# A change to a kernel

A Trainium2 kernel in Tile for eight cores. Each change is traced through the code before it is run; then its result is given, and at the end why.

## The inputs

From the reference program:

~~~python
D_MODEL = 1024
BATCH = 1
SEQ = 1024
DEPTH = 1
ATT_HEADS = 8
HEAD_DIM = 64
ATT_WIDTH = ATT_HEADS * HEAD_DIM
CONV_GROUPS = 8
CONV_WIDTH = D_MODEL - ATT_WIDTH
CONV_K = 3
FFN_CONV_K = 3
D_FF = 2816
Q_BLOCK = 128
RMS_EPS = 1e-6
IN_COLS = 3 * ATT_WIDTH + 3 * CONV_WIDTH + 2 * D_MODEL
IN_SPLITS = (ATT_WIDTH, 2 * ATT_WIDTH, 3 * ATT_WIDTH,
             3 * ATT_WIDTH + CONV_WIDTH, 3 * ATT_WIDTH + 2 * CONV_WIDTH,
             3 * ATT_WIDTH + 3 * CONV_WIDTH, 3 * ATT_WIDTH + 3 * CONV_WIDTH + D_MODEL)
kernel_name = "hybrid_stickbreak_shortconv_convffn"
_drawn_inputs = setup_float32
def setup_float32(seed: int = 0) -> dict:
    key = jax.random.key(0)
    ks = jax.random.split(key, 14)
    f32 = jnp.float32
    def nrm(k, shape, fan_in):
        return jax.random.normal(k, shape, f32) * (fan_in ** -0.5)
    def gain(k):
        return 1.0 + 0.05 * jax.random.normal(k, (DEPTH, D_MODEL), f32)
    return {
        "x": jax.random.normal(ks[0], (BATCH, SEQ, D_MODEL), f32),
        "norm_mix_pre": gain(ks[1]),
        "w_in": nrm(ks[2], (DEPTH, D_MODEL, IN_COLS), D_MODEL),
        "conv_mix_w": nrm(ks[3], (DEPTH, CONV_K, CONV_WIDTH), CONV_K),
        "w_att_branch": nrm(ks[4], (DEPTH, ATT_WIDTH, D_MODEL), ATT_WIDTH),
        "w_conv_branch": nrm(ks[5], (DEPTH, CONV_WIDTH, D_MODEL), CONV_WIDTH),
        "w_out": nrm(ks[6], (DEPTH, D_MODEL, D_MODEL), D_MODEL),
        "norm_mix_post": gain(ks[7]),
        "norm_ffn_pre": gain(ks[8]),
        "w_up": nrm(ks[9], (DEPTH, D_MODEL, 2 * D_FF), D_MODEL),
        "conv_ffn_w": nrm(ks[10], (DEPTH, FFN_CONV_K, 2 * D_FF), FFN_CONV_K),
        "w_down": nrm(ks[11], (DEPTH, D_FF, D_MODEL), D_FF),
        "norm_ffn_post": gain(ks[12]),
    }
def setup_float32(seed=0):
    import zlib
    import numpy as np
    out = dict(_drawn_inputs(seed))
    spreads = {}
    factors = {}
    for name, (base, spread) in spreads.items():
        noise = np.random.default_rng([zlib.crc32(name.encode()), seed]).standard_normal(out[name].shape)
        drawn = base * np.exp(spread * noise) if base else spread * noise
        out[name] = __import__('jax').numpy.asarray(drawn.astype(out[name].dtype))
    for name, factor in factors.items():
        out[name] = (out[name] * factor).astype(out[name].dtype)
    return out
def setup_inputs():
    return {k: jnp.asarray(v).astype(jnp.bfloat16) for k, v in setup_float32(0).items()}
~~~

## The kernel

This version passes the check below.

~~~python
import numpy as np
import concourse.bass as bass
from concourse import mybir
from concourse import masks
from concourse.libnrt import PhysicalAddress, get_dma_mask_from_physical, logical_to_physical_core_id
from concourse.replica_groups import get_hbm_peer
dt = mybir.dt
BF = dt.bfloat16
F32 = dt.float32
AF = mybir.ActivationFunctionType
ALU = mybir.AluOpType
ENG = mybir.EngineType
GROUPS = [list(range(8))]
EPS = 1e-6
NB = 66
def input_shard_spec():
    return {"conv_mix_w": (None, None, ("core_a", "core_b", "hbm")), "w_down": (None, "hbm", None)}
def overlap(ap2d, col0, n, stride, width):
    part = list(ap2d.ap)[0]
    return bass.AP(ap2d.tensor, ap2d.offset + col0, [list(part), [stride, n], [1, width]])
def kernel(tc, ins, outs):
    with tc.manual_schedule(engines={ENG.Pool, ENG.SP}):
        body(tc, ins, outs)
def body(tc, ins, outs):
    nc = tc.nc
    x, w_in, w_up, w_down = ins["x"], ins["w_in"], ins["w_up"], ins["w_down"]
    out = outs[0]
    V, S, T, G = nc.vector, nc.scalar, nc.tensor, nc.gpsimd
    pid = nc.sync.partition_id()
    maskdram = nc.inline_tensor(
        np.array([[0.0] * 2 + [1.0] * 2] + [[1.0] * 4] * 7, dtype=np.float32), name="halo_mask")
    def after(later, earlier):
        tc.add_manual_dep(
            later.ins, earlier.ins.name,
            mybir.DependencyInfo(mybir.DependencyClass.Sync, mybir.DependencyReason.DATA),
            reason="pace the weight stream")
    def behind(later, earlier):
        tc.add_manual_dep(
            later.ins, earlier.ins.name,
            mybir.DependencyInfo(mybir.DependencyClass.NoSync, mybir.DependencyReason.DATA),
            reason="issue order")
        return later
    loads = []
    def wload(o, i, lag=4):
        d = nc.sync.dma_start(out=o, in_=i)
        if len(loads) >= lag:
            after(d, loads[-lag])
        loads.append(d)
        return d
    with tc.sbuf_pool(name="keep", bufs=1) as keep, tc.sbuf_pool(name="big", bufs=1) as big, \
            tc.psum_pool(name="ps", bufs=1) as ps:
        def bank(tag, bufs, dtype=F32, cols=512):
            return ps.tile([128, cols], dtype, tag=tag, bufs=bufs, name=tag)
        mm = lambda dtype=F32, cols=512: bank("mm", 2, dtype, cols)
        cur = [0]
        def at(off, shape, dtype, name):
            n = int(np.prod(shape[1:])) * (4 if dtype == F32 else 2)
            cur[0] = off + (n + 31) // 32 * 32
            return big.tile(shape, dtype, name=name, offset=off)
        nxt = lambda shape, dtype, name: at(cur[0], shape, dtype, name)
        R0, R1, R2 = 0, 16384, 32768
        hall = [[at(R0 + 8192 * h + 4096 * q, [128, 8, 4, 64], BF, f"hall{h}{q}") for q in range(2)] for h in range(2)]
        cur[0] = R1
        wT = [nxt([128, 8, 128], BF, f"wT{i}") for i in range(5)]
        xo = nxt([128, 1024], BF, "xo")
        xn = nxt([128, 1024], BF, "xn")
        hmine = [[nxt([128, 4, 64], BF, f"hmine{h}{q}") for q in range(2)] for h in range(2)]
        cur[0] = R2
        wac = nxt([128, 8, 1024], BF, "wac")
        wo = nxt([128, 8, 1024], BF, "wo")
        wu = [nxt([128, 2, 8, 256 if j < 5 else 128], BF, f"wu{j}") for j in range(6)]
        wd = [nxt([128, 1024], BF, f"wd{j}") for j in range(11)]
        R4 = cur[0]
        qz = nxt([128, 1024], BF, "qz")
        kz = nxt([128, 1024], BF, "kz")
        vcb = nxt([128, 1024], BF, "vcb")
        vtok = nxt([128, 8, 128], BF, "vtok")
        cv = nxt([128, 1024], BF, "cv")
        ut = nxt([128, 1026], BF, "ut")
        es = [nxt([128, 512], F32, f"e{i}") for i in range(3)]
        sps = [nxt([128, 512], BF, f"sp{i}") for i in range(3)]
        ws = [nxt([128, 512], BF, f"w{i}") for i in range(3)]
        tss = [nxt([128, 512], BF, f"ts{i}") for i in range(2)]
        ident = keep.tile([128, 128], BF, name="ident")
        onesm = keep.tile([128, 128], BF, name="onesm")
        onesm4 = keep.tile([128, 128], BF, name="onesm4")
        g_postB = keep.tile([128, 8, NB], BF, name="g_postB")
        g_ffnB = keep.tile([128, 8, NB], BF, name="g_ffnB")
        pairm = keep.tile([128, 128], F32, name="pairm")
        vecs = keep.tile([128, 160], F32, name="vecs")
        epsc = keep.tile([128, 1], F32, name="epsc")
        xT = keep.tile([128, 2, 8, NB], BF, name="xT")
        x1T = keep.tile([128, 2, 8, NB], BF, name="x1T")
        h2 = [keep.tile([128, 2, 8, NB], BF, name=f"h2_{h}") for h in range(2)]
        frecv = [keep.tile([128, 512], BF, name=f"frecv{h}") for h in range(2)]
        x1tok = [keep.tile([128, 512], BF, name=f"x1tok{h}") for h in range(2)]
        g_fpost = keep.tile([128, 512], BF, name="g_fpost")
        oc = keep.tile([128, 1026], BF, name="oc")
        gs = keep.tile([128, 2, 1026], BF, name="gs")
        ocin = [keep.tile([128, 8, NB], BF, name=f"ocin{h}") for h in range(2)]
        gsin = [keep.tile([128, 2, 8, NB], BF, name=f"gsin{h}") for h in range(2)]
        ntri = keep.tile([128, 128], BF, name="ntri")
        nones = keep.tile([128, 128], BF, name="nones")
        m01 = keep.tile([128, 128], BF, name="m01")
        mneg = keep.tile([128, 128], BF, name="mneg")
        s1 = keep.tile([90, 128], BF, name="s1")
        s3 = keep.tile([3, 128], BF, name="s3")
        cmix = keep.tile([128, 3], F32, name="cmix")
        hm4 = keep.tile([4, 1], F32, name="hm4")
        xh = keep.tile([4, 1024], BF, name="xh")
        ssq = keep.tile([128, 2], F32, name="ssq")
        rstd = keep.tile([128, 1], F32, name="rstd")
        s0 = keep.tile([8, 128], BF, name="s0")
        g_pre = keep.tile([128, 8], F32, name="g_pre")
        g_post = vecs[:, 8:16]
        g_ffn = vecs[:, 16:24]
        def cw(i, c):
            o = 24 + 33 * (c // 11) + 11 * i + c % 11
            return vecs[:, o:o + 1]
        apid = S.partition_id()
        nc.sync.dma_start(out=xo[0:64, :], in_=x[0, bass.ds(pid * 64, 64), :])
        S.dma_start(out=xo[64:128, :], in_=x[0, bass.ds(apid * 64 + 512, 64), :])
        S.preload_act_table_set("natural_log_exp_and_others")
        V.memset(s3[:], 0.0)
        V.memset(s1[:], 0.0)
        g8 = lambda nm: ins[nm][0].rearrange("(a b) -> a b", b=128)
        nc.sync.dma_start(out=s0[:], in_=g8("norm_mix_pre"))
        def win(t, half, c0, n):
            src = w_in[0].rearrange("(k p) c -> p k c", p=128)
            return wload(wT[t][:, :, half: half + n], src[:, :, bass.ds(c0, n)], lag=6)
        win(0, 0, pid * 64, 64)
        win(0, 64, pid * 64 + 512, 64)
        win(1, 0, pid * 64 + 1024, 64)
        win(1, 64, pid * 64 + 1536, 64)
        pb = pid % 2
        with tc.collective(replica_groups=GROUPS, shared_outs=[t[:] for hh in hall for t in hh], sems=4, stream="h") as cc:
            masks.make_identity(nc, ident[:])
            V.memset(epsc[:], EPS)
            V.memset(onesm[:], 1.0 / 1024)
            V.memset(onesm4[:], 1.0 / 4096)
            masks.make_lower_triangular(nc, ntri[:], val=-1.0, diag=True)
            G.memset(nones[:], -1.0)
            G.memset(m01[:], 1.0)
            G.affine_select(out=m01[:], in_=m01[:], pattern=[[1, 128]], compare_op=ALU.is_gt,
                            fill=0.0, base=0, channel_multiplier=-1)
            G.memset(mneg[:], 0.0)
            G.affine_select(out=mneg[:], in_=mneg[:], pattern=[[1, 128]], compare_op=ALU.is_gt,
                            fill=-1e30, base=0, channel_multiplier=-1)
            V.memset(oc[:, 0:2], 0.0)
            V.memset(ut[:, 0:2], 0.0)
            V.memset(qz[64:128, :], 0.0)
            V.memset(kz[64:128, :], 0.0)
            V.memset(vtok[:, :, 64:128], 0.0)
            V.memset(gs[:, :, 0:2], 0.0)
            pv0 = bank("av", 2, BF, 1024)
            T.transpose(pv0[:, 0:8], s0[:], ident[0:8, 0:8])
            V.tensor_copy(g_pre[:], pv0[:, 0:8])
            for h in range(2):
                R = slice(64 * h, 64 * h + 64)
                S.activation(xn[R, 0:512], xo[R, 0:512], AF.Square, accum_out=ssq[R, 0:1])
                V.scalar_tensor_tensor(xn[R, 512:1024], xo[R, 512:1024], 1.0, xo[R, 512:1024], op0=ALU.mult, op1=ALU.mult,
                                       accum_out=ssq[R, 1:2])
                V.tensor_tensor(rstd[R], ssq[R, 0:1], ssq[R, 1:2], op=ALU.add)
                S.activation(rstd[R], rstd[R], AF.Ln, bias=epsc[R], scale=1.0 / 1024)
                S.activation(rstd[R], rstd[R], AF.Exp, scale=-0.5)
                V.tensor_scalar(xn[R], xo[R], rstd[R], None, op0=ALU.mult)
                pt = mm(BF, 512)
                for k in range(8):
                    T.transpose(pt[:, k * 64:(k + 1) * 64], xn[R, k * 128:(k + 1) * 128], ident[R, R])
                for q in range(2):
                    hm = V.tensor_tensor(hmine[h][q][:], pt[:, 256 * q:256 * q + 256].rearrange("p (k t) -> p k t", t=64),
                                         g_pre[:, 4 * q:4 * q + 4].unsqueeze(2).to_broadcast([128, 4, 64]), op=ALU.mult)
                    inc = cc.remote_dma_broadcast_einops(
                        hall[h][q][:].rearrange("p r k t -> p r (k t)"), hmine[h][q][:].rearrange("p k t -> p (k t)"),
                        remote_sem=cc.sems[2 * h + q], repeat="R p f -> S p R f")
            for h in range(2):
                for q in range(2):
                    cc.wait_inc(cc.sems[2 * h + q], inc, acquire=[hall[h][q][:]])
        scratch = bank("av", 2)
        for _ in range(10):
            T.matmul(scratch[:, 0:256], hmine[0][0][:, 0:2, :].rearrange("p a b -> p (a b)"),
                     hmine[0][0][:].rearrange("p a b -> p (a b)"), start=True, stop=True)
        def small_vectors():
            pv = mm(BF, 1024)
            T.transpose(pv[:, 0:90], s1[:], ident[0:90, 0:90])
            T.transpose(pv[:, 156:159], s3[:], ident[0:3, 0:3])
            d = V.tensor_copy(vecs[:, 0:90], pv[:, 0:90])
            tc.add_manual_dep(d.ins, hm.ins.name, mybir.DependencyInfo(
                mybir.DependencyClass.NoSync, mybir.DependencyReason.DATA), reason="behind the first norm")
            V.tensor_copy(cmix[:], pv[:, 156:159])
            V.tensor_scalar(g_postB[:], g_post.unsqueeze(2).to_broadcast([128, 8, NB]), 0.5, None, op0=ALU.mult)
            V.tensor_copy(g_ffnB[:], g_ffn.unsqueeze(2).to_broadcast([128, 8, NB]))
        d = win(2, 0, pid * 64 + 2048, 64)
        after(d, hm)
        win(2, 64, pid * 64 + 2560, 64)
        win(3, 0, pid * 128 + 3072, 128)
        win(4, 0, pid * 128 + 4096, 128)
        nc.sync.dma_start(out=xh[0:2, :], in_=x[0, bass.ds((pid * 64 + 1022) % 1024, 2), :])
        nc.sync.dma_start(out=xh[2:4, :], in_=x[0, bass.ds(pid * 64 + 510, 2), :])
        nc.sync.dma_start(out=hm4[:], in_=maskdram[bass.ds(pid, 1), :].rearrange("a b -> b a"))
        nc.sync.dma_start(out=s1[8:16, :], in_=g8("norm_mix_post"))
        nc.sync.dma_start(out=s1[16:24, :], in_=g8("norm_ffn_pre"))
        nc.sync.dma_start(out=s3[:, 64:128], in_=ins["conv_mix_w"][0, :, :])
        cfw = ins["conv_ffn_w"][0].rearrange("i (c b) -> i c b", b=128)
        for part in range(2):
            for i in range(3):
                c0 = 24 + 33 * part + 11 * i
                nc.sync.dma_start(out=s1[c0:c0 + 11, :], in_=cfw[i, bass.ds(pb * 11 + 22 * part, 11), :])
        for r in range(0, 8, 2):
            wload(wac[0:64, r:r + 2, :], ins["w_att_branch"][0].rearrange("(r c) n -> c r n", c=64)[:, r:r + 2, :])
            wload(wac[64:128, r:r + 2, :], ins["w_conv_branch"][0].rearrange("(r c) n -> c r n", c=64)[:, r:r + 2, :])
        for b in range(2):
            wload(g_fpost[64 * b:64 * b + 64, :],
                  ins["norm_ffn_post"][0:1, 512 * b:512 * b + 512].to_broadcast([64, 512]))
        for k in range(8):
            wload(wo[:, k, :], ins["w_out"][0].rearrange("(k p) n -> p k n", p=128)[:, k, :])
        upv = w_up[0].rearrange("(k p) c -> p k c", p=128)
        for j in range(6):
            n = 256 if j < 5 else 128
            for part in range(2):
                for kk in range(0, 8, 4):
                    wload(wu[j][:, part, kk:kk + 4], upv[:, kk:kk + 4, bass.ds(pb * 1408 + 2816 * part + 256 * j, n)])
        for j in range(11):
            wload(wd[j][:], w_down[0, 128 * j:128 * (j + 1), :])
        def proj(t, h):
            p = mm()
            for k in range(8):
                T.matmul(p[:].rearrange("p (r t) -> p r t", t=64), wT[t][:, k, :], hall[h][k // 4][:, :, k % 4, :],
                         start=(k == 0), stop=(k == 7))
            return p
        cnt = {"e": 0, "sp": 0, "w": 0, "ts": 0}
        def rot(lst, key):
            cnt[key] += 1
            return lst[(cnt[key] - 1) % len(lst)]
        gate_ops = []
        def gates(h):
            for gi in range(2):
                p = proj(3 + gi, h)
                g = S.activation(gs[:, gi, 2 + 512 * h: 514 + 512 * h], p[:], AF.Tanh, scale=0.5)
                behind(g, gate_set)
                gate_ops.append(g)
        def exchange_gates(h):
            with tc.collective(replica_groups=GROUPS, shared_outs=[gsin[h][:]], sems=1, stream=f"g{h}") as cc:
                inc = 0
                for gi in range(2):
                    inc += cc.remote_dma_broadcast_einops(
                        gsin[h][:, gi], overlap(gs[:, gi], 512 * h, 8, 64, NB),
                        remote_sem=cc.sems[0], rearrange="R p S f -> S p R f")
                cc.wait_inc(cc.sems[0], inc, acquire=[gsin[h][:]])
        def exchange_heads(h):
            with tc.collective(replica_groups=GROUPS, shared_outs=[ocin[h][:]], sems=1, stream=f"o{h}") as cc:
                inc = cc.remote_dma_broadcast_einops(
                    ocin[h][:], overlap(oc[:], 512 * h, 8, 64, NB),
                    remote_sem=cc.sems[0], rearrange="R p S f -> S p R f")
                cc.wait_inc(cc.sems[0], inc, acquire=[ocin[h][:]])
        L, H = slice(0, 64), slice(64, 128)
        def qkv(h):
            t0 = 512 * h
            c = slice(t0, t0 + 512)
            p = proj(0, h)
            S.mul(qz[L, c], p[L, :], 0.125)
            V.tensor_copy(kz[L, c], p[H, :])
            p = proj(1, h)
            V.tensor_copy(vcb[:, c], p[:])
            pvt = mm(BF, 512)
            for j in range(4):
                T.transpose(pvt[:, j * 64:(j + 1) * 64], vcb[L, t0 + 128 * j: t0 + 128 * (j + 1)], ident[0:64, 0:64])
            V.tensor_copy(vtok[:, 4 * h:4 * h + 4, 0:64], pvt[:, 0:256].rearrange("p (j d) -> p j d", d=64))
        last_exp = [None]
        rs_set, rs_ops, gelus = [], [], []
        def table_set(name, *earlier):
            d = S.preload_act_table_set(name)
            for e in earlier:
                behind(d, e)
            return d
        def attention(h):
            t0 = 512 * h
            top = 4 * h + 3
            av = bank("av", 2)
            prev = None
            for i in range(top, -1, -1):
                c0 = max(0, 128 * (i - 4 * h))
                diag = i >= 4 * h
                n = 512 - c0
                cs = slice(c0, 512)
                ki = kz[:, 128 * i:128 * (i + 1)]
                qi = qz[:, t0 + c0: t0 + 512]
                z = bank("z", 2)
                T.matmul(z[:, cs], ki, qi, start=True, stop=True)
                e = rot(es, "e")
                S.activation(e[:, cs], z[:, cs], AF.Exp)
                S.activation(e[:, cs], e[:, cs], AF.Ln, bias=1.0)
                sp = rot(sps, "sp")
                V.scalar_tensor_tensor(sp[:, cs], e[:, cs], 40.0, z[:, cs], op0=ALU.min, op1=ALU.max)
                if diag:
                    V.tensor_tensor(sp[:, c0:c0 + 128], sp[:, c0:c0 + 128], m01[:], op=ALU.mult)
                P = bank("P", 2)
                T.matmul(P[:, cs], ki, qi, start=True, stop=False)
                if diag:
                    T.matmul(P[:, c0:c0 + 128], ident[:], mneg[:], start=False, stop=False)
                if prev is not None:
                    pc = max(0, 128 * (i + 1 - 4 * h))
                    T.matmul(P[:, pc:512], nones[:], prev[:, pc:512], start=False, stop=False)
                T.matmul(P[:, cs], ntri[:], sp[:, cs], start=False, stop=True)
                w = rot(ws, "w")
                last_exp[0] = S.activation(w[:, cs], P[:, cs], AF.Exp)
                vi = vtok[:, i, :]
                if diag:
                    T.matmul(av[:, c0:c0 + 128], vi, w[:, c0:c0 + 128], start=(i == top), stop=False)
                    if n > 128:
                        T.matmul(av[:, c0 + 128:512], vi, w[:, c0 + 128:512], start=False, stop=(i == 0))
                else:
                    T.matmul(av[:], vi, w[:], start=False, stop=(i == 0))
                if i > 0:
                    if prev is None:
                        prev = sp
                    else:
                        nt = rot(tss, "ts")
                        pc = max(0, 128 * (i + 1 - 4 * h))
                        V.tensor_tensor(nt[:, pc:512], prev[:, pc:512], sp[:, pc:512], op=ALU.add)
                        if pc > c0:
                            V.tensor_copy(nt[:, c0:pc], sp[:, c0:pc])
                        prev = nt
            V.tensor_copy(oc[0:64, 2 + t0:2 + t0 + 512], av[0:64, :])
        def conv(h):
            t0 = 512 * h
            p = proj(2, h)
            c = cv[H, t0:t0 + 512]
            V.tensor_copy(c, p[0:64, :])
            V.tensor_tensor(ut[H, 2 + t0:514 + t0], p[H, :], c, op=ALU.mult)
            V.tensor_scalar(c, ut[H, t0:t0 + 512], cmix[H, 0:1], None, op0=ALU.mult)
            V.scalar_tensor_tensor(c, ut[H, t0 + 1:t0 + 513], cmix[H, 1:2], c, op0=ALU.mult, op1=ALU.add)
            V.scalar_tensor_tensor(c, ut[H, t0 + 2:t0 + 514], cmix[H, 2:3], c, op0=ALU.mult, op1=ALU.add)
            V.tensor_tensor(oc[H, 2 + t0:514 + t0], c, vcb[H, t0:t0 + 512], op=ALU.mult)
        def residual():
            behind(V.tensor_scalar(xh[:], xh[:], hm4[:], None, op0=ALU.mult), last_exp[0])
            pr = mm(BF, 1024)
            for k in range(8):
                T.transpose(pr[:, k * 128:(k + 1) * 128], xo[:, k * 128:(k + 1) * 128], ident[:])
            V.tensor_copy(xT[:, :, :, 2:NB], pr[:].rearrange("p (k h t) -> p h k t", h=2, t=64))
            pr2 = mm(BF, 1024)
            for k in range(8):
                T.transpose(pr2[:, k * 4:(k + 1) * 4], xh[:, k * 128:(k + 1) * 128], ident[0:4, 0:4])
            V.tensor_copy(xT[:, :, :, 0:2], pr2[:, 0:32].rearrange("p (k h t) -> p h k t", h=2, t=2))
        def newton_rsqrt(ms, n):
            v, y, t = [keep.tile([128, NB], F32, name=f"rs{i}", tag=f"rs{i}", bufs=1)[:, 0:n] for i in range(3)]
            V.tensor_scalar(v, ms, EPS, None, op0=ALU.add)
            V.tensor_scalar(y.bitcast(dt.int32), v.bitcast(dt.int32), -0.5, 1597463007.0, op0=ALU.mult, op1=ALU.add)
            for _ in range(3):
                V.scalar_tensor_tensor(t, v, -0.5, y, op0=ALU.mult, op1=ALU.mult)
                V.tensor_tensor(t, t, y, op=ALU.mult)
                V.scalar_tensor_tensor(y, t, 1.5, y, op0=ALU.add, op1=ALU.mult)
            return y
        def rsqrt(ms, n, scale=1.0):
            r = keep.tile([128, NB], F32, name="r", tag="r", bufs=4)[:, 0:n]
            behind(S.activation(r, ms, AF.Ln, bias=epsc[:], scale=scale), rs_set[-1])
            rs_ops.append(S.activation(r, r, AF.Exp, scale=-0.5))
            return r
        def mid(h):
            mg = keep.tile([128, 8, NB], BF, name=f"mg{h}")
            for b in range(2):
                ya, yc = bank("z", 2), bank("P", 2)
                for c in range(4):
                    ct = 4 * b + c
                    for r in range(8):
                        T.matmul(ya[:, c * NB:(c + 1) * NB], wac[0:64, r, ct * 128:(ct + 1) * 128], ocin[h][0:64, r, :],
                                 start=(r == 0), stop=(r == 7))
                        T.matmul(yc[:, c * NB:(c + 1) * NB], wac[64:128, r, ct * 128:(ct + 1) * 128], ocin[h][64:128, r, :],
                                 start=(r == 0), stop=(r == 7))
                v3 = lambda p: p[:, 0:4 * NB].rearrange("p (c t) -> p c t", t=NB)
                t1 = keep.tile([128, 4, NB], BF, name="t1", tag="t1", bufs=2)
                t2 = keep.tile([128, 4, NB], BF, name="t2", tag="t2", bufs=2)
                for gi, (t, y) in enumerate(((t1, ya), (t2, yc))):
                    V.scalar_tensor_tensor(t[:], gsin[h][:, gi, 4 * b:4 * b + 4, :], 1.0, v3(y), op0=ALU.add, op1=ALU.mult)
                V.tensor_tensor(mg[:, 4 * b:4 * b + 4, :], t1[:], t2[:], op=ALU.add)
            ms = bank("av", 2)
            m2 = [bank("z", 2), bank("P", 2)]
            for kb in range(2):
                for b in range(2):
                    for c in range(4):
                        ct = 4 * b + c
                        for k in range(4 * kb, 4 * kb + 4):
                            T.matmul(m2[b][:, c * NB:(c + 1) * NB], wo[:, k, ct * 128:(ct + 1) * 128], mg[:, k, :],
                                     start=(k == 0 and c == 0), stop=(k == 7 and c == 3))
            m2g = keep.tile([128, 8, NB], F32, name="m2g", tag="m2g", bufs=1)
            for b in range(2):
                sq = keep.tile([128, 4 * NB], BF, name="sq", tag="sq", bufs=2)
                S.activation(sq[:], m2[b][:, 0:4 * NB], AF.Square)
                V.tensor_tensor(m2g[:, 4 * b:4 * b + 4, :], m2[b][:, 0:4 * NB].rearrange("p (c t) -> p c t", t=NB),
                                g_postB[:, 4 * b:4 * b + 4, :], op=ALU.mult)
                for c in range(4):
                    T.matmul(ms[:, 0:NB], onesm4[:], sq[:, c * NB:(c + 1) * NB],
                             start=(b == 0 and c == 0), stop=(b == 1 and c == 3))
            r1 = rsqrt(ms[:, 0:NB], NB)
            ms2 = bank("av", 2)
            x1h = x1T[:, h]
            for b in range(2):
                a = keep.tile([128, 4, NB], BF, name="aa", tag="aa", bufs=2)
                cs = slice(4 * b, 4 * b + 4)
                V.tensor_tensor(a[:], m2g[:, cs, :], r1.unsqueeze(1).to_broadcast([128, 4, NB]), op=ALU.mult)
                V.tensor_tensor(x1h[:, cs, :], a[:], xT[:, h, cs, :], op=ALU.add)
                sq = keep.tile([128, 4, NB], BF, name="sq", tag="sq", bufs=2)
                S.activation(sq[:], x1h[:, cs, :], AF.Square)
                for c in range(4):
                    T.matmul(ms2[:, 0:NB], onesm[:], sq[:, c, :],
                             start=(b == 0 and c == 0), stop=(b == 1 and c == 3))
            r2 = rsqrt(ms2[:, 0:NB], NB)
            hg = keep.tile([128, 8, NB], BF, name="hg", tag="hg", bufs=1)
            V.tensor_tensor(hg[:], x1h, g_ffnB[:], op=ALU.mult)
            V.tensor_tensor(h2[h][:, 0], hg[:], r2.unsqueeze(1).to_broadcast([128, 8, NB]), op=ALU.mult)
        def to_pair(dst, src, name):
            with tc.collective(replica_groups=GROUPS, shared_outs=[dst], sems=1, stream=name) as cc:
                for arm in tc.SwitchCoreId([ENG.Pool], n=128):
                    peer = get_hbm_peer(arm.pa)
                    cc.remote_dma(dst, src, remote_sem=cc.sems[0], pid=peer.peer_pid,
                                  routing_id=peer.peer_routing_id, dma_engine_mask=peer.peer_dma_mask)
                cc.wait_inc(cc.sems[0], 16, acquire=[dst], expected_ns=1500)
        qkv(0)
        attention(0)
        qkv(1)
        small_vectors()
        attention(1)
        gate_set = table_set("exp_and_others", last_exp[0])
        conv(0)
        exchange_heads(0)
        conv(1)
        gates(0)
        exchange_gates(0)
        exchange_heads(1)
        gates(1)
        exchange_gates(1)
        rs_set.append(table_set("natural_log_exp_and_others", *gate_ops))
        V.tensor_tensor(pairm[:, 0:64], ident[:, 0:64], ident[:, 64:128], op=ALU.add)
        V.tensor_scalar(pairm[:, 64:128], pairm[:, 0:64], 1.0 / 1024, None, op0=ALU.mult)
        V.tensor_copy(pairm[:, 0:64], pairm[:, 64:128])
        residual()
        mid(0)
        to_pair(h2[0][:, 1], h2[0][:, 0], "h2a")
        mid(1)
        to_pair(h2[1][:, 1], h2[1][:, 0], "h2b")
        gelu_set = table_set("gelu_apprx_tanh_and_others", *rs_ops)
        cur[0] = R4
        pT = [nxt([128, 11, 2, 64], BF, f"pT{h}") for h in range(2)]
        t0s = [nxt([128, 2, 64], F32, f"t0_{i}") for i in range(22)]
        gls = [nxt([128, 2, 64], BF, f"gl{i}") for i in range(4)]
        yos = [nxt([128, 512], BF, f"yo{h}") for h in range(2)]
        yts = [nxt([128, 512], F32, f"yt{h}") for h in range(2)]
        fsend = [nxt([128, 512], BF, f"fsend{h}") for h in range(2)]
        fj = nxt([128, 512], BF, "fj")
        yall = [at(R0 + 8192 * h, [128, 8, 512], BF, f"yall{h}") for h in range(2)]
        for h in range(2):
            G.memset(yall[h][:], 0.0)
        tags = [("mm", 2), ("z", 2), ("P", 2)]
        c2 = {"u": 0, "t": 0, "g": 0}
        def up(j, h):
            tag, bufs = tags[c2["u"] % 3]
            c2["u"] += 1
            p = bank(tag, bufs)
            ts = []
            for part in (1, 0):
                u = p[:, part * 2 * NB: (part + 1) * 2 * NB].rearrange("p (s t) -> p s t", t=NB)
                for k in range(8):
                    T.matmul(u, wu[j // 2][:, part, k, (j % 2) * 128:(j % 2) * 128 + 128],
                             h2[h][:, :, k, :], start=(k == 0), stop=(k == 7))
            for part in (1, 0):
                ct = 11 * part + j
                u = p[:, part * 2 * NB: (part + 1) * 2 * NB].rearrange("p (s t) -> p s t", t=NB)
                t0 = t0s[c2["t"] % 22][:]
                c2["t"] += 1
                S.activation(t0, u[:, :, 0:64], AF.Copy, scale=cw(0, ct))
                V.scalar_tensor_tensor(t0, u[:, :, 1:65], cw(1, ct), t0, op0=ALU.mult, op1=ALU.add)
                V.scalar_tensor_tensor(t0, u[:, :, 2:66], cw(2, ct), t0, op0=ALU.mult, op1=ALU.add)
                ts.append(t0)
            gl = gls[c2["g"] % 4][:]
            c2["g"] += 1
            gelus.append(behind(S.activation(gl, ts[0], AF.Gelu_apprx_tanh), gelu_set))
            V.tensor_tensor(pT[h][:, j], gl, ts[1], op=ALU.mult)
        def tokens(h):
            px = mm(BF, 512)
            for k in range(8):
                b = k // 4
                T.transpose(px[64 * b:64 * b + 64, 128 * (k % 4):128 * (k % 4) + 128], x1T[:, h, k, 2:NB], ident[:])
            V.tensor_copy(x1tok[h][:], px[:])
        def down(h):
            fp, f = bank("av", 2), bank("av", 2)
            for slot, acc in ((1, fp), (0, f)):
                for j in range(11):
                    for b in range(2):
                        if slot == 0 and j == 9 and b == 0:
                            T.matmul(f[:], ident[:], frecv[h][:], start=False, stop=False)
                        T.matmul(acc[64 * b:64 * b + 64, :], pT[h][:, j, slot], wd[j][:, 512 * b:512 * (b + 1)],
                                 start=(j == 0), stop=(j == 10))
                if slot == 1:
                    S.copy(fsend[h][:, 0:256], fp[:, 0:256])
                    V.tensor_copy(fsend[h][:, 256:512], fp[:, 256:512])
                    to_pair(frecv[h][:], fsend[h][:], f"f{h}")
            fs = keep.tile([128, 1], F32, name=f"fs{h}")
            S.activation(fj[:], f[:], AF.Square, accum_out=fs[:])
            V.tensor_tensor(yts[h][:], f[:], g_fpost[:], op=ALU.mult)
            pm = mm()
            T.matmul(pm[:, 0:1], pairm[:], fs[:], start=True, stop=True)
            fr = rsqrt(pm[:, 0:1], 1) if h == 1 else newton_rsqrt(pm[:, 0:1], 1)
            V.scalar_tensor_tensor(yos[h][:], yts[h][:], fr, x1tok[h][:], op0=ALU.mult, op1=ALU.add)
        def send(h):
            with tc.collective(replica_groups=GROUPS, shared_outs=[yall[h][:]], sems=1, stream=f"y{h}") as cc:
                for arm in tc.SwitchCoreId([ENG.Pool], n=128):
                    r = arm.logical % 8
                    dst = logical_to_physical_core_id(arm.logical - r, arm.node_id_4)
                    pa = PhysicalAddress.from_phys(dst, node_id=arm.node_id_4)
                    cc.remote_dma(yall[h][:, r, :], yos[h][:], remote_sem=cc.sems[0], pid=pa.pnc, routing_id=pa.rid,
                                  dma_engine_mask=get_dma_mask_from_physical(int(arm), dst))
                    if r == 0:
                        base = arm.logical
                        n = sum(get_dma_mask_from_physical(
                            logical_to_physical_core_id(base + q, arm.node_id_4), dst).bit_count() for q in range(8))
                        cc.wait_inc(cc.sems[0], n, acquire=[yall[h][:]], expected_ns=1500)
            for b in range(2):
                o = out[0, 512 * h:512 * (h + 1), 512 * b:512 * (b + 1)].rearrange("(r t) c -> t r c", t=64)
                nc.sync.dma_start(out=o, in_=yall[h][64 * b:64 * b + 64, :, :])
        for h in range(2):
            for j in range(11):
                up(j, h)
            if h == 1:
                rs_set.append(table_set("natural_log_exp_and_others", *gelus[-2:]))
            tokens(h)
            down(h)
            send(h)
~~~

## The check

Each version is built for the chip and then run in the instruction-level simulator with its race detector on. The run must end, and the outputs must be finite and agree with the reference within bounds. A version can fail by a data race, a semaphore race, a deadlock, NaN or inf, wrong values, a read of memory that it has not written, or a refusal by the build. The simulator fills memory that was never written with NaN and refuses most reads of bytes that still belong to an earlier tile. Tile gives a tile its slot at its first write; tiles of one tag take their slots in the order in which the code first writes them, while other ready work may be reordered; a deadlock over slots is found when the kernel is built.

## Change 1, to the kernel above

~~~diff
--- before.py
+++ after.py
@@ -13,6 +13,7 @@
 GROUPS = [list(range(8))]
 EPS = 1e-6
 NB = 66
+NT0 = 18
 def input_shard_spec():
     return {"conv_mix_w": (None, None, ("core_a", "core_b", "hbm")), "w_down": (None, "hbm", None)}
 def overlap(ap2d, col0, n, stride, width):
@@ -51,7 +52,7 @@
             tc.psum_pool(name="ps", bufs=1) as ps:
         def bank(tag, bufs, dtype=F32, cols=512):
             return ps.tile([128, cols], dtype, tag=tag, bufs=bufs, name=tag)
-        mm = lambda dtype=F32, cols=512: bank("mm", 2, dtype, cols)
+        mm = lambda dtype=F32, cols=512: bank("mm", 1, dtype, cols)
         cur = [0]
         def at(off, shape, dtype, name):
             n = int(np.prod(shape[1:])) * (4 if dtype == F32 else 2)
@@ -61,8 +62,10 @@
         R0, R1, R2 = 0, 16384, 32768
         hall = [[at(R0 + 8192 * h + 4096 * q, [128, 8, 4, 64], BF, f"hall{h}{q}") for q in range(2)] for h in range(2)]
         cur[0] = R1
-        wT = [nxt([128, 8, 128], BF, f"wT{i}") for i in range(5)]
+        wT = [nxt([128, 8, 128], BF, f"wT{i}") for i in range(3)]
         xo = nxt([128, 1024], BF, "xo")
+        R1b = cur[0]
+        wT += [nxt([128, 8, 128], BF, f"wT{i}") for i in range(3, 5)]
         xn = nxt([128, 1024], BF, "xn")
         hmine = [[nxt([128, 4, 64], BF, f"hmine{h}{q}") for q in range(2)] for h in range(2)]
         cur[0] = R2
@@ -81,6 +84,8 @@
         sps = [nxt([128, 512], BF, f"sp{i}") for i in range(3)]
         ws = [nxt([128, 512], BF, f"w{i}") for i in range(3)]
         tss = [nxt([128, 512], BF, f"ts{i}") for i in range(2)]
+        R5 = cur[0]
+        xh = at(R1b + 4096, [4, 1024], BF, "xh")
         ident = keep.tile([128, 128], BF, name="ident")
         onesm = keep.tile([128, 128], BF, name="onesm")
         onesm4 = keep.tile([128, 128], BF, name="onesm4")
@@ -107,7 +112,6 @@
         s3 = keep.tile([3, 128], BF, name="s3")
         cmix = keep.tile([128, 3], F32, name="cmix")
         hm4 = keep.tile([4, 1], F32, name="hm4")
-        xh = keep.tile([4, 1024], BF, name="xh")
         ssq = keep.tile([128, 2], F32, name="ssq")
         rstd = keep.tile([128, 1], F32, name="rstd")
         s0 = keep.tile([8, 128], BF, name="s0")
@@ -128,10 +132,8 @@
         def win(t, half, c0, n):
             src = w_in[0].rearrange("(k p) c -> p k c", p=128)
             return wload(wT[t][:, :, half: half + n], src[:, :, bass.ds(c0, n)], lag=6)
-        win(0, 0, pid * 64, 64)
-        win(0, 64, pid * 64 + 512, 64)
-        win(1, 0, pid * 64 + 1024, 64)
-        win(1, 64, pid * 64 + 1536, 64)
+        win(3, 0, pid * 128 + 3072, 128)
+        win(4, 0, pid * 128 + 4096, 128)
         pb = pid % 2
         with tc.collective(replica_groups=GROUPS, shared_outs=[t[:] for hh in hall for t in hh], sems=4, stream="h") as cc:
             masks.make_identity(nc, ident[:])
@@ -152,7 +154,7 @@
             V.memset(kz[64:128, :], 0.0)
             V.memset(vtok[:, :, 64:128], 0.0)
             V.memset(gs[:, :, 0:2], 0.0)
-            pv0 = bank("av", 2, BF, 1024)
+            pv0 = bank("av", 1, BF, 1024)
             T.transpose(pv0[:, 0:8], s0[:], ident[0:8, 0:8])
             V.tensor_copy(g_pre[:], pv0[:, 0:8])
             for h in range(2):
@@ -162,7 +164,7 @@
                                        accum_out=ssq[R, 1:2])
                 V.tensor_tensor(rstd[R], ssq[R, 0:1], ssq[R, 1:2], op=ALU.add)
                 S.activation(rstd[R], rstd[R], AF.Ln, bias=epsc[R], scale=1.0 / 1024)
-                S.activation(rstd[R], rstd[R], AF.Exp, scale=-0.5)
+                norm_exp = S.activation(rstd[R], rstd[R], AF.Exp, scale=-0.5)
                 V.tensor_scalar(xn[R], xo[R], rstd[R], None, op0=ALU.mult)
                 pt = mm(BF, 512)
                 for k in range(8):
@@ -176,7 +178,7 @@
             for h in range(2):
                 for q in range(2):
                     cc.wait_inc(cc.sems[2 * h + q], inc, acquire=[hall[h][q][:]])
-        scratch = bank("av", 2)
+        scratch = bank("av", 1)
         for _ in range(10):
             T.matmul(scratch[:, 0:256], hmine[0][0][:, 0:2, :].rearrange("p a b -> p (a b)"),
                      hmine[0][0][:].rearrange("p a b -> p (a b)"), start=True, stop=True)
@@ -190,22 +192,26 @@
             V.tensor_copy(cmix[:], pv[:, 156:159])
             V.tensor_scalar(g_postB[:], g_post.unsqueeze(2).to_broadcast([128, 8, NB]), 0.5, None, op0=ALU.mult)
             V.tensor_copy(g_ffnB[:], g_ffn.unsqueeze(2).to_broadcast([128, 8, NB]))
-        d = win(2, 0, pid * 64 + 2048, 64)
+        d = win(1, 0, pid * 64 + 1024, 64)
         after(d, hm)
+        win(1, 64, pid * 64 + 1536, 64)
+        win(0, 0, pid * 64, 64)
+        win(0, 64, pid * 64 + 512, 64)
+        win(2, 0, pid * 64 + 2048, 64)
         win(2, 64, pid * 64 + 2560, 64)
-        win(3, 0, pid * 128 + 3072, 128)
-        win(4, 0, pid * 128 + 4096, 128)
-        nc.sync.dma_start(out=xh[0:2, :], in_=x[0, bass.ds((pid * 64 + 1022) % 1024, 2), :])
-        nc.sync.dma_start(out=xh[2:4, :], in_=x[0, bass.ds(pid * 64 + 510, 2), :])
-        nc.sync.dma_start(out=hm4[:], in_=maskdram[bass.ds(pid, 1), :].rearrange("a b -> b a"))
-        nc.sync.dma_start(out=s1[8:16, :], in_=g8("norm_mix_post"))
-        nc.sync.dma_start(out=s1[16:24, :], in_=g8("norm_ffn_pre"))
-        nc.sync.dma_start(out=s3[:, 64:128], in_=ins["conv_mix_w"][0, :, :])
+        gpid = G.partition_id()
+        G.dma_start(out=xh[0:2, :], in_=x[0, bass.ds((gpid * 64 + 1022) % 1024, 2), :])
+        G.dma_start(out=xh[2:4, :], in_=x[0, bass.ds(gpid * 64 + 510, 2), :])
+        G.dma_start(out=hm4[:], in_=maskdram[bass.ds(gpid, 1), :].rearrange("a b -> b a"))
+        G.dma_start(out=s1[8:16, :], in_=g8("norm_mix_post"))
+        G.dma_start(out=s1[16:24, :], in_=g8("norm_ffn_pre"))
+        G.dma_start(out=s3[:, 64:128], in_=ins["conv_mix_w"][0, :, :])
         cfw = ins["conv_ffn_w"][0].rearrange("i (c b) -> i c b", b=128)
+        gpb = gpid % 2
         for part in range(2):
             for i in range(3):
                 c0 = 24 + 33 * part + 11 * i
-                nc.sync.dma_start(out=s1[c0:c0 + 11, :], in_=cfw[i, bass.ds(pb * 11 + 22 * part, 11), :])
+                G.dma_start(out=s1[c0:c0 + 11, :], in_=cfw[i, bass.ds(gpb * 11 + 22 * part, 11), :])
         for r in range(0, 8, 2):
             wload(wac[0:64, r:r + 2, :], ins["w_att_branch"][0].rearrange("(r c) n -> c r n", c=64)[:, r:r + 2, :])
             wload(wac[64:128, r:r + 2, :], ins["w_conv_branch"][0].rearrange("(r c) n -> c r n", c=64)[:, r:r + 2, :])
@@ -222,8 +228,14 @@
                     wload(wu[j][:, part, kk:kk + 4], upv[:, kk:kk + 4, bass.ds(pb * 1408 + 2816 * part + 256 * j, n)])
         for j in range(11):
             wload(wd[j][:], w_down[0, 128 * j:128 * (j + 1), :])
+        early = ["m", "m", "mm"]
         def proj(t, h):
-            p = mm()
+            if early:
+                tag = early[0]
+                early.append(early.pop(0))
+                p = bank(tag, 2 if tag == "m" else 1)
+            else:
+                p = mm()
             for k in range(8):
                 T.matmul(p[:].rearrange("p (r t) -> p r t", t=64), wT[t][:, k, :], hall[h][k // 4][:, :, k % 4, :],
                          start=(k == 0), stop=(k == 7))
@@ -232,12 +244,12 @@
         def rot(lst, key):
             cnt[key] += 1
             return lst[(cnt[key] - 1) % len(lst)]
-        gate_ops = []
+        gate_ops, gate_set = [], []
         def gates(h):
             for gi in range(2):
                 p = proj(3 + gi, h)
                 g = S.activation(gs[:, gi, 2 + 512 * h: 514 + 512 * h], p[:], AF.Tanh, scale=0.5)
-                behind(g, gate_set)
+                behind(g, gate_set[0])
                 gate_ops.append(g)
         def exchange_gates(h):
             with tc.collective(replica_groups=GROUPS, shared_outs=[gsin[h][:]], sems=1, stream=f"g{h}") as cc:
@@ -266,7 +278,7 @@
             for j in range(4):
                 T.transpose(pvt[:, j * 64:(j + 1) * 64], vcb[L, t0 + 128 * j: t0 + 128 * (j + 1)], ident[0:64, 0:64])
             V.tensor_copy(vtok[:, 4 * h:4 * h + 4, 0:64], pvt[:, 0:256].rearrange("p (j d) -> p j d", d=64))
-        last_exp = [None]
+        last_exp, att_set = [None], []
         rs_set, rs_ops, gelus = [], [], []
         def table_set(name, *earlier):
             d = S.preload_act_table_set(name)
@@ -276,7 +288,7 @@
         def attention(h):
             t0 = 512 * h
             top = 4 * h + 3
-            av = bank("av", 2)
+            av = bank("av", 1)
             prev = None
             for i in range(top, -1, -1):
                 c0 = max(0, 128 * (i - 4 * h))
@@ -288,7 +300,7 @@
                 z = bank("z", 2)
                 T.matmul(z[:, cs], ki, qi, start=True, stop=True)
                 e = rot(es, "e")
-                S.activation(e[:, cs], z[:, cs], AF.Exp)
+                behind(S.activation(e[:, cs], z[:, cs], AF.Exp), att_set[0])
                 S.activation(e[:, cs], e[:, cs], AF.Ln, bias=1.0)
                 sp = rot(sps, "sp")
                 V.scalar_tensor_tensor(sp[:, cs], e[:, cs], 40.0, z[:, cs], op0=ALU.min, op1=ALU.max)
@@ -359,7 +371,7 @@
         def mid(h):
             mg = keep.tile([128, 8, NB], BF, name=f"mg{h}")
             for b in range(2):
-                ya, yc = bank("z", 2), bank("P", 2)
+                ya, yc = bank("m", 2), bank("m", 2)
                 for c in range(4):
                     ct = 4 * b + c
                     for r in range(8):
@@ -373,8 +385,8 @@
                 for gi, (t, y) in enumerate(((t1, ya), (t2, yc))):
                     V.scalar_tensor_tensor(t[:], gsin[h][:, gi, 4 * b:4 * b + 4, :], 1.0, v3(y), op0=ALU.add, op1=ALU.mult)
                 V.tensor_tensor(mg[:, 4 * b:4 * b + 4, :], t1[:], t2[:], op=ALU.add)
-            ms = bank("av", 2)
-            m2 = [bank("z", 2), bank("P", 2)]
+            m2 = [bank("m", 2), bank("m", 2)]
+            ms, ms2 = [m[:, 5 * NB:6 * NB] for m in m2]
             for kb in range(2):
                 for b in range(2):
                     for c in range(4):
@@ -389,10 +401,9 @@
                 V.tensor_tensor(m2g[:, 4 * b:4 * b + 4, :], m2[b][:, 0:4 * NB].rearrange("p (c t) -> p c t", t=NB),
                                 g_postB[:, 4 * b:4 * b + 4, :], op=ALU.mult)
                 for c in range(4):
-                    T.matmul(ms[:, 0:NB], onesm4[:], sq[:, c * NB:(c + 1) * NB],
+                    T.matmul(ms, onesm4[:], sq[:, c * NB:(c + 1) * NB],
                              start=(b == 0 and c == 0), stop=(b == 1 and c == 3))
-            r1 = rsqrt(ms[:, 0:NB], NB)
-            ms2 = bank("av", 2)
+            r1 = rsqrt(ms, NB)
             x1h = x1T[:, h]
             for b in range(2):
                 a = keep.tile([128, 4, NB], BF, name="aa", tag="aa", bufs=2)
@@ -402,9 +413,9 @@
                 sq = keep.tile([128, 4, NB], BF, name="sq", tag="sq", bufs=2)
                 S.activation(sq[:], x1h[:, cs, :], AF.Square)
                 for c in range(4):
-                    T.matmul(ms2[:, 0:NB], onesm[:], sq[:, c, :],
+                    T.matmul(ms2, onesm[:], sq[:, c, :],
                              start=(b == 0 and c == 0), stop=(b == 1 and c == 3))
-            r2 = rsqrt(ms2[:, 0:NB], NB)
+            r2 = rsqrt(ms2, NB)
             hg = keep.tile([128, 8, NB], BF, name="hg", tag="hg", bufs=1)
             V.tensor_tensor(hg[:], x1h, g_ffnB[:], op=ALU.mult)
             V.tensor_tensor(h2[h][:, 0], hg[:], r2.unsqueeze(1).to_broadcast([128, 8, NB]), op=ALU.mult)
@@ -415,45 +426,50 @@
                     cc.remote_dma(dst, src, remote_sem=cc.sems[0], pid=peer.peer_pid,
                                   routing_id=peer.peer_routing_id, dma_engine_mask=peer.peer_dma_mask)
                 cc.wait_inc(cc.sems[0], 16, acquire=[dst], expected_ns=1500)
+        gate_set.append(table_set("exp_and_others", norm_exp))
+        gates(0)
+        gates(1)
+        att_set.append(table_set("natural_log_exp_and_others", *gate_ops))
+        rs_set.append(att_set[0])
         qkv(0)
+        exchange_gates(0)
+        exchange_gates(1)
         attention(0)
+        conv(0)
         qkv(1)
+        exchange_heads(0)
         small_vectors()
-        attention(1)
-        gate_set = table_set("exp_and_others", last_exp[0])
-        conv(0)
-        exchange_heads(0)
-        conv(1)
-        gates(0)
-        exchange_gates(0)
-        exchange_heads(1)
-        gates(1)
-        exchange_gates(1)
-        rs_set.append(table_set("natural_log_exp_and_others", *gate_ops))
-        V.tensor_tensor(pairm[:, 0:64], ident[:, 0:64], ident[:, 64:128], op=ALU.add)
+        behind(V.tensor_tensor(pairm[:, 0:64], ident[:, 0:64], ident[:, 64:128], op=ALU.add), last_exp[0])
         V.tensor_scalar(pairm[:, 64:128], pairm[:, 0:64], 1.0 / 1024, None, op0=ALU.mult)
         V.tensor_copy(pairm[:, 0:64], pairm[:, 64:128])
         residual()
+        early.clear()
         mid(0)
         to_pair(h2[0][:, 1], h2[0][:, 0], "h2a")
+        attention(1)
+        conv(1)
+        exchange_heads(1)
+        yall = [[at(R0 + 8192 * h + 4096 * g, [128, 4, 512], BF, f"yall{h}{g}") for g in range(2)] for h in range(2)]
+        for h in range(2):
+            for g in range(2):
+                G.memset(yall[h][g][:], 0.0)
         mid(1)
         to_pair(h2[1][:, 1], h2[1][:, 0], "h2b")
-        gelu_set = table_set("gelu_apprx_tanh_and_others", *rs_ops)
+        gelu_set = table_set("gelu_apprx_tanh_and_others", last_exp[0], *rs_ops)
+        cur[0] = R1b
+        pT = [nxt([128, 11, 2, 64], BF, f"pT{h}") for h in range(2)]
+        gls = [nxt([128, 2, 64], BF, f"gl{i}") for i in range(4)]
+        fj = nxt([128, 512], BF, "fj")
         cur[0] = R4
-        pT = [nxt([128, 11, 2, 64], BF, f"pT{h}") for h in range(2)]
-        t0s = [nxt([128, 2, 64], F32, f"t0_{i}") for i in range(22)]
-        gls = [nxt([128, 2, 64], BF, f"gl{i}") for i in range(4)]
         yos = [nxt([128, 512], BF, f"yo{h}") for h in range(2)]
         yts = [nxt([128, 512], F32, f"yt{h}") for h in range(2)]
         fsend = [nxt([128, 512], BF, f"fsend{h}") for h in range(2)]
-        fj = nxt([128, 512], BF, "fj")
-        yall = [at(R0 + 8192 * h, [128, 8, 512], BF, f"yall{h}") for h in range(2)]
-        for h in range(2):
-            G.memset(yall[h][:], 0.0)
-        tags = [("mm", 2), ("z", 2), ("P", 2)]
+        cur[0] = R5
+        t0s = [nxt([128, 2, 64], F32, f"t0_{i}") for i in range(NT0)]
+        tags = [("mm", 1), ("z", 2), ("P", 2), ("av", 1), ("z", 2), ("P", 2)]
         c2 = {"u": 0, "t": 0, "g": 0}
         def up(j, h):
-            tag, bufs = tags[c2["u"] % 3]
+            tag, bufs = tags[c2["u"] % 6]
             c2["u"] += 1
             p = bank(tag, bufs)
             ts = []
@@ -465,7 +481,7 @@
             for part in (1, 0):
                 ct = 11 * part + j
                 u = p[:, part * 2 * NB: (part + 1) * 2 * NB].rearrange("p (s t) -> p s t", t=NB)
-                t0 = t0s[c2["t"] % 22][:]
+                t0 = t0s[c2["t"] % NT0][:]
                 c2["t"] += 1
                 S.activation(t0, u[:, :, 0:64], AF.Copy, scale=cw(0, ct))
                 V.scalar_tensor_tensor(t0, u[:, :, 1:65], cw(1, ct), t0, op0=ALU.mult, op1=ALU.add)
@@ -482,46 +498,56 @@
                 T.transpose(px[64 * b:64 * b + 64, 128 * (k % 4):128 * (k % 4) + 128], x1T[:, h, k, 2:NB], ident[:])
             V.tensor_copy(x1tok[h][:], px[:])
         def down(h):
-            fp, f = bank("av", 2), bank("av", 2)
+            fp, f = bank("m", 2), bank("m", 2)
             for slot, acc in ((1, fp), (0, f)):
                 for j in range(11):
                     for b in range(2):
-                        if slot == 0 and j == 9 and b == 0:
-                            T.matmul(f[:], ident[:], frecv[h][:], start=False, stop=False)
                         T.matmul(acc[64 * b:64 * b + 64, :], pT[h][:, j, slot], wd[j][:, 512 * b:512 * (b + 1)],
-                                 start=(j == 0), stop=(j == 10))
+                                 start=(j == 0), stop=(j == 10 and slot == 1))
                 if slot == 1:
                     S.copy(fsend[h][:, 0:256], fp[:, 0:256])
                     V.tensor_copy(fsend[h][:, 256:512], fp[:, 256:512])
                     to_pair(frecv[h][:], fsend[h][:], f"f{h}")
-            fs = keep.tile([128, 1], F32, name=f"fs{h}")
-            S.activation(fj[:], f[:], AF.Square, accum_out=fs[:])
+            T.matmul(f[:], ident[:], frecv[h][:], start=False, stop=True)
+            fs = keep.tile([128, 2], F32, name=f"fs{h}")
+            S.activation(fj[:, 0:256], f[:, 0:256], AF.Square, accum_out=fs[:, 0:1])
             V.tensor_tensor(yts[h][:], f[:], g_fpost[:], op=ALU.mult)
+            S.activation(fj[:, 256:512], f[:, 256:512], AF.Square, accum_out=fs[:, 1:2])
             pm = mm()
-            T.matmul(pm[:, 0:1], pairm[:], fs[:], start=True, stop=True)
+            for i in range(2):
+                T.matmul(pm[:, 0:1], pairm[:], fs[:, i:i + 1], start=(i == 0), stop=(i == 1))
             fr = rsqrt(pm[:, 0:1], 1) if h == 1 else newton_rsqrt(pm[:, 0:1], 1)
             V.scalar_tensor_tensor(yos[h][:], yts[h][:], fr, x1tok[h][:], op0=ALU.mult, op1=ALU.add)
         def send(h):
-            with tc.collective(replica_groups=GROUPS, shared_outs=[yall[h][:]], sems=1, stream=f"y{h}") as cc:
+            with tc.collective(replica_groups=GROUPS, shared_outs=[yall[h][0][:], yall[h][1][:]], sems=2,
+                               stream=f"y{h}") as cc:
                 for arm in tc.SwitchCoreId([ENG.Pool], n=128):
                     r = arm.logical % 8
                     dst = logical_to_physical_core_id(arm.logical - r, arm.node_id_4)
                     pa = PhysicalAddress.from_phys(dst, node_id=arm.node_id_4)
-                    cc.remote_dma(yall[h][:, r, :], yos[h][:], remote_sem=cc.sems[0], pid=pa.pnc, routing_id=pa.rid,
-                                  dma_engine_mask=get_dma_mask_from_physical(int(arm), dst))
+                    cc.remote_dma(yall[h][r // 4][:, r % 4, :], yos[h][:], remote_sem=cc.sems[r // 4], pid=pa.pnc,
+                                  routing_id=pa.rid, dma_engine_mask=get_dma_mask_from_physical(int(arm), dst))
                     if r == 0:
-                        base = arm.logical
-                        n = sum(get_dma_mask_from_physical(
-                            logical_to_physical_core_id(base + q, arm.node_id_4), dst).bit_count() for q in range(8))
-                        cc.wait_inc(cc.sems[0], n, acquire=[yall[h][:]], expected_ns=1500)
-            for b in range(2):
-                o = out[0, 512 * h:512 * (h + 1), 512 * b:512 * (b + 1)].rearrange("(r t) c -> t r c", t=64)
-                nc.sync.dma_start(out=o, in_=yall[h][64 * b:64 * b + 64, :, :])
-        for h in range(2):
-            for j in range(11):
-                up(j, h)
-            if h == 1:
-                rs_set.append(table_set("natural_log_exp_and_others", *gelus[-2:]))
-            tokens(h)
-            down(h)
-            send(h)
+                        for g in range(2):
+                            n = sum(get_dma_mask_from_physical(
+                                logical_to_physical_core_id(arm.logical + 4 * g + q, arm.node_id_4), dst).bit_count()
+                                for q in range(4))
+                            cc.wait_inc(cc.sems[g], n, acquire=[yall[h][g][:]], expected_ns=1500)
+            for g in range(2):
+                for b in range(2):
+                    o = out[0, 512 * h + 256 * g:512 * h + 256 * g + 256, 512 * b:512 * (b + 1)].rearrange(
+                        "(r t) c -> t r c", t=64)
+                    nc.sync.dma_start(out=o, in_=yall[h][g][64 * b:64 * b + 64, :, :])
+        for j in range(11):
+            up(j, 0)
+        for j in range(6):
+            up(j, 1)
+        tokens(0)
+        down(0)
+        send(0)
+        for j in range(6, 11):
+            up(j, 1)
+        rs_set.append(table_set("natural_log_exp_and_others", *gelus))
+        tokens(1)
+        down(1)
+        send(1)
~~~

### Trace

1. Hunks in order.
- `NT0 = 18` is added. Tag "mm" goes from 2 buffers to 1.
- `wT` is split around `xo`, with R1b behind it. `xh` moves from `keep` onto R1b+4096. R5 is taken after `tss`.
- The first weight loads become wT3 and wT4; wT1, wT0 and wT2 follow, paced behind `hm`.
- "av" goes to 1 buffer. `norm_exp` is named.
- The xh, hm4, s1 and s3 loads move from SP to Pool, using `gpid` and `gpb`.
- `proj` rotates over `early`. `gate_set` and `att_set` become lists.
- `mid` uses tag "m". `ms` and `ms2` become columns 330:396 of the two `m2` banks.
- The top-level call order is rewritten.
- `yall` is split in four. `pT`, `gls` and `fj` move to R1b, and `t0s` to R5. `up` rotates over six entries.
- `down` adds `frecv` last and squares in two halves. `send` uses two semaphores. The final loop is unrolled.

2. PSUM: mm 1 + av 1 + m 2 + z 2 + P 2 = 8 banks of 2 KiB, which fills PSUM exactly. The old count was also 8.

3. SBUF, `big`:
- R2 = 32768. wac and wo end at 65536, wu (45056) at 110592, wd (22528) at 133120 = R4.
- Five 2048-byte tiles end at 143360, ut (2080) at 145440, es at 151584, sps at 154656, ws at 157728, and tss at 159776 = R5.
- t0s is 18·512 = 9216, giving 168992.

4. SBUF, `keep`:
- Fixed tiles: ident, onesm and onesm4 768; g_postB and g_ffnB 2112; pairm 512; vecs 640; epsc 32; xT and x1T 4224; h2 4224; frecv 2048; x1tok 2048; g_fpost 1024; oc 2080; gs 4128; ocin 2112; gsin 4224; four masks 1024; s1 and s3 512; cmix, hm4, ssq and rstd 128; s0 256; g_pre 32. Sum 32128.
- Later tiles: rs 864, r 1152, mg 2112, t1 and t2 2176, m2g 2112, sq 1088, aa 1088, hg 1056, fs 64. Sum 11712.
- Total 168992 + 43840 = 212832, against about 208 KiB, the usable size the Trainium skill's SBUF page gives. Almost nothing remains, but it fits.

5. Region R1b = 24576. wT3 and wT4 end at 28672, xn at 30720, and hmine at 32768 = R2. `xh` lies exactly on xn. Its DMAs come after the transposes that read xn, so the release of xn orders them. The later pT, gls and fj take 5632 + 1024 + 1024 and end at 32256, below R2. wT3 and wT4 are last read in `gates(1)` and xh in `residual`, both earlier in the code. Closed.

6. Could one "mm" buffer form a cycle? The nine early proj calls take m, m, mm, m, m, mm, m, m, mm. In `qkv(0)`, `proj(0,0)` takes m and `proj(1,0)` takes mm, then `pvt` takes mm. The vcb copy frees the mm bank, and the transposes need vcb anyway. In `residual`, pr is drained by a Vector copy before pr2. No tile needs a later one of its tag in order to be released.

7. Does `ms` inside `m2[0]` destroy sums? The m2 groups write columns 0:264 and finish at k=7, c=3. The first `ms` matmul has start=True, which per the Trainium skill's PSUM page clears the written-bits of the whole bank and not the data. By then m2[0] only awaits readers, and those are traced before the ms matmuls. The b=1 readers use m2[1]. ms2 starts in m2[1] after m2[1] has been read. Columns 330:396 are inside 512. No loss.

8. Semaphores in `send`: ranks 0..3 signal `cc.sems[0]` and ranks 4..7 signal `cc.sems[1]`. The waits sum the mask bits for `4 * g + q`, q = 0..3, into the same destination, so each count matches its senders. The output DMA covers rows 512h+256g to +256, that is 4 ranks of 64. The yall memsets follow `conv(1)`, the last reader of hall.

9. Halo columns. `exchange_gates(1)` reads gs columns 512..1025; 512 and 513 come from `gates(0)` and the rest from `gates(1)`. `exchange_heads(0)` reads oc 0..513, written by the memset, `attention(0)` and `conv(0)`. All of these calls precede their exchange.

10. Pool runs in code order. It waits for gates, then heads(0), then h2a, which needs `mid(0)`, then heads(1). `mid(0)` needs gsin[0], ocin[0] and xT, and the Pool work behind those is earlier in the queue. `attention(1)` needs nothing from Pool after h2a. No cycle.

11. Moved calls and the values they read. The new order is: gates(0), gates(1), qkv(0), exchange_gates(0), exchange_gates(1), attention(0), `conv(0)`, qkv(1), exchange_heads(0), `small_vectors()`, pairm, residual, mid(0). What does `conv(0)` read?
- wT[2] is loaded by the win calls. hall comes from the collective.
- vcb[H, 0:512] is written by `qkv(0)`. ut[:, 0:2] comes from a memset.
- The taps are read in `V.tensor_scalar(c, ut[H, t0:t0 + 512], cmix[H, 0:1], ...)`, then in `cmix[H, 1:2]` and `cmix[H, 2:3]`.

12. Who writes cmix? `cmix = keep.tile([128, 3], F32, name="cmix")` only declares it. The s3 DMA fills s3, not cmix. The single writer is `V.tensor_copy(cmix[:], pv[:, 156:159])` inside `small_vectors()`. In the passing code that call stood before `conv(0)`; now it stands two calls after it. Dependencies come from accesses in traced order, so the three tap reads see no earlier write. The later copy is at most a write after those reads, and nothing makes the reads wait for it. `behind` and `after` add no such edge either.

13. Do other `small_vectors` results have the same trouble? g_postB and g_ffnB are first read in `mid(0)`, and vecs through `cw` in `up`; both are later. `conv(1)` also follows. Only the three cmix reads in `conv(0)` are early.

14. Consequence: cmix holds no written value, and has no slot either, since a slot comes with the first write. If the read were executed, the fill is NaN, and it would spread through c into oc[H] and to every core. The unwritten read itself comes before any NaN result.

15. Remaining places. `down` closes f with the identity matmul, start=False, over all 128 partitions, after both column halves began with start=True at j=0. The two pairm matmuls form one accumulation group. `att_set` is filled before `attention(0)`, and `rs_set` before `mid(0)`. These hold.

16. Weighing: the thin SBUF margin is a small risk of a build refusal. The cmix read is certain on every schedule, because the only write is traced after it. The forecast is a read of never-written memory at the first tap of `conv(0)`. NaN is the alternative label if such reads are let through.

Verdict before the run: it reads memory that it has not written, or goes out of bounds (chance of passing: 3 in 100).

### Result

The version read memory that it had not written, or went out of bounds.

~~~text
concourse.bass_interp.WorkerFailure: Worker process crashed during simulation: 1 (exit code 1), 2 (exit code 1), 3 (exit code 1), 4 (exit code 1), 5 (exit code 1), 6 (exit code 1), 7 (exit code 1), 8 (exit code 1)
Worker 1 raised RuntimeError: Attempt to read data for sbuf tensor cmix_188 (id: 87) accessed memory that's uninitialized
(The other workers' errors are in this exception's `raised`, and on stderr.)
~~~

## Trying a fix

Steps 11 to 14 found this fault. The message's `cmix_188` is the tile `cmix`, read by the first tap of `conv(0)`; worker 1's error shows only that tensor, and id 87 is its identifier. `small_vectors()` must be traced before `conv(0)`; step 13 clears the other results.

~~~diff
--- before.py
+++ after.py
@@ -436,8 +436,8 @@
         exchange_gates(1)
         attention(0)
+        small_vectors()
         conv(0)
         qkv(1)
         exchange_heads(0)
-        small_vectors()
         behind(V.tensor_tensor(pairm[:, 0:64], ident[:, 0:64], ident[:, 64:128], op=ALU.add), last_exp[0])
         V.tensor_scalar(pairm[:, 64:128], pairm[:, 0:64], 1.0 / 1024, None, op0=ALU.mult)
~~~

The copy into `cmix` is now traced before all three taps, so they wait for it. Its single "mm" bank follows `pvt` of `qkv(0)` and is drained by two Vector copies, with no dependence on later work. The Pool loads of s1 and s3 come before the gate exchanges. PSUM and SBUF totals stay unchanged. What remains is a hidden fault in the new `mid`, `down` or `send` code, which the stopped run may not have reached. Chance of passing: 85 in 100.

The patched version passed the check.

The run confirms that the reads of `cmix` were the fault and that no second one hid behind them in the simulator; the patched version was not run on a chip. The patch cures the fault: the taps now wait for a value they need. It gives up no part of change 1, and `conv(0)`, `qkv(1)` and `exchange_heads(0)` are now traced after the work of `small_vectors()`; of these only `conv(0)` reads its results. The code shows no other early reader to mend.

## Why change 1 failed

The rule that decides the case comes from Tile's tracking of accesses in traced order: a read gets a wait only for a write traced before it. In the kernel before the change, `small_vectors()` stood before `attention(1)`, and so before `conv(0)`, which protected the taps.

A chip would be harmed too (not run): the taps would be whatever bytes SBUF held, and `exchange_heads(0)` would send the wrong convolution to every core.

The trace in hindsight. The forecast was right, and by the real cause. Steps 11 and 12 decided it: the three tap reads, then the single writer of `cmix`.

Step 12 is false in "now it stands two calls after it": `small_vectors()` is the third call after `conv(0)`, with `qkv(1)` and `exchange_heads(0)` between. Step 14 is false in "has no slot either": the simulator read the bytes of a placed tensor.

The totals of 212832 bytes and 8 banks recount correctly. Step 16's doubt about the SBUF margin is settled, since this version was built and simulated. The cycle, semaphore and pool-order findings of steps 6, 8 and 10 are settled for the simulator by the patched version, which differs only in the place of the `small_vectors()` call.

To carry over. When a change reorders calls to helpers, list for each reader whose place relative to a writer may have changed which call writes every operand, pointer scalars included, and check that this call is traced earlier.
